# A change to a kernel

A Trainium2 kernel in Tile. Each change is traced through the code before it is run; then its result is given, and at the end why.

## The inputs

From the reference program:

~~~python
D_MODEL = 1024
BATCH = 1
SEQ = 512
DEPTH = 2
DEC_BATCH = 8
DEC_SEQ = 1
PAST_LEN = 4096
PAGE_SIZE = 128
N_AB = (DEPTH + 1) // 2
N_C = DEPTH // 2
D_S5 = D_MODEL // 2
S5_GROUP = 16
S5_GROUPS = D_S5 // S5_GROUP
S5_STATE = 64
D_HG = D_MODEL // 2
HG_DK = 128
HG_HEADS = D_HG // HG_DK
HG_DV = D_HG // HG_HEADS
HG_CHUNK = 16
D_AB_IN = D_S5 + 4 * D_HG
D_CONF = D_MODEL
CONF_W = 31
N_MEM = 256
X_HEADS = 4
X_HEAD_DIM = D_MODEL // X_HEADS
D_FF = ((8 * D_MODEL // 3 + 127) // 128) * 128
FFN_W = 3
EPS = 1e-6
N_NORMS = 7
NG_MIX_PRE, NG_MIX_POST, NG_X_PRE, NG_X_POST, NG_FFN_PRE, NG_FFN_POST, NG_MEM = range(N_NORMS)
kernel_name = 'hybrid_s5_hgrn2_conformer_decoder_step'
~~~

The reference program's inputs, by name, type and shape:

~~~text
x_prompt: float32 [1, 512, 1024]
x_sample: float32 [8, 1, 1024]
cache_mem_k: float32 [2, 8, 256, 4, 256]
cache_mem_v: float32 [2, 8, 256, 4, 256]
state_s5_re: float32 [1, 8, 32, 64]
state_s5_im: float32 [1, 8, 32, 64]
state_hgrn: float32 [1, 8, 4, 128, 128]
state_conf: float32 [1, 8, 30, 1024]
state_ffn: float32 [2, 8, 2, 2816]
mem_prompt: float32 [1, 256, 1024]
norm_gains: float32 [2, 7, 1024]
w_ab_in: float32 [1, 1024, 2560]
w_ab_out: float32 [1, 1024, 1024]
s5_lambda_re: float32 [1, 32, 64]
s5_lambda_im: float32 [1, 32, 64]
s5_b_re: float32 [1, 32, 64, 16]
s5_b_im: float32 [1, 32, 64, 16]
s5_c_re: float32 [1, 32, 16, 64]
s5_c_im: float32 [1, 32, 16, 64]
s5_d: float32 [1, 512]
s5_log_dt: float32 [1, 32]
s5_w_glu: float32 [1, 512, 512]
s5_b_glu: float32 [1, 512]
hg_lb_logits: float32 [1, 512]
hg_gnorm: float32 [1, 512]
w_conf_in: float32 [1, 1024, 2048]
conf_dw: float32 [1, 31, 1024]
conf_dw_b: float32 [1, 1024]
conf_ln_g: float32 [1, 1024]
conf_ln_b: float32 [1, 1024]
w_conf_out: float32 [1, 1024, 1024]
w_xq: float32 [2, 1024, 1024]
w_xk: float32 [2, 1024, 1024]
w_xv: float32 [2, 1024, 1024]
w_xo: float32 [2, 1024, 1024]
w_ffn_in: float32 [2, 1024, 5632]
ffn_dw: float32 [2, 3, 2816]
ffn_dw_b: float32 [2, 2816]
w_ffn_out: float32 [2, 2816, 1024]
~~~

## The kernel

This version passes the check below. Parts that the changes do not touch are left out, as marked.

~~~python
import math
from contextlib import ExitStack
import numpy as np
import concourse.bass as bass
import concourse.tile as tile
from concourse import mybir
F32 = mybir.dt.float32
F32R = mybir.dt.float32r
I32 = mybir.dt.int32
AF = mybir.ActivationFunctionType
ALU = mybir.AluOpType
AX = mybir.AxisListType
PSUM = bass.MemoryType.PSUM
DRAM = bass.MemoryType.DRAM
P = 128
D = 1024
KC = D // P
LP = 512
NB = 8
NT = LP + NB
# ... lines 21 to 26 left out
RF = ()
RC = ()
CUT0 = (2, 1)
CUTC = (2, 1)
CUTQ = (0, 1)
CUTF = (2, 1)
GW = (10, 11, 12, 13, 14)
HGRN = (('t', 0), ('L', (0, 1, 2, 3)), 0, ('L', (0, 1, 2, 3)), ('s', 0), ('t', 1), ('q', 0), 1, ('L', (0, 1, 2, 3)), ('s', 1), 2, ('q', 1), ('L', (0, 1, 2, 3)), ('t', 2), ('s', 2), ('q', 2), ('L', (0, 1, 2, 3)), ('L', (0, 1, 2, 3)), ('M',), ('o', 0), ('t', 3), ('L', (0, 1, 2, 3)), ('s', 3), ('q', 3), ('K', 0), 3, ('V', 0), ('K', 1), ('K', 2), ('V', 1), ('o', 2), ('N', 0), ('N', 1), 4, ('K', 3), ('V', 2), 5, ('V', 3), ('N', 2), ('N', 3), ('R',))
MEMN = (-1, -1, -1, -1)
MEMG = ((0, 1, 2, 3), ())
CPAIR = (1, 3)
NE = "VG"
# ... lines 39 to 46 stand in the diff
ATT = 'p0 p1 s7 t0 m0 p2 t1 b0 b1 v0 b2 b3 p3 t2 b4 b5 t3 b6 b7 f0 v1'
DIRECT1 = 4
POOL_X = (3, 6, 7)
NPART = 6
DEPTH = 2
NM = 256
XH = 4
NFF = 22
QUARTERS = ((0, 6), (6, 12), (12, 17), (17, 22))
CW = 31
EPS = 1e-6
NG = 32
TS5 = 8
NK5 = LP // TS5
U5 = NK5 + 2 * NB
H5 = NK5 + NB
# ... lines 63 to 65 left out
def _cols(n):
    a = _col[0]
    _col[0] += n
    return a
PC_G = _cols(DEPTH * 7 * KC)
PC_D = _cols(4)
PC_BG = _cols(4)
PC_LB = _cols(4)
PC_GN = _cols(4)
PC_CW = _cols(CW * KC)
PC_CB = _cols(KC)
PC_LG = _cols(KC)
PC_LNB = _cols(KC)
PC_FW = _cols(DEPTH * 3 * NFF)
PC_FB = _cols(DEPTH * NFF)
# ... lines 81 to 87 stand in the diff
NSLAB = 21
def trunk(ctx, tc, I, O, dbg=None):
    nc = tc.nc
    V, A, G, T = nc.vector, nc.scalar, nc.gpsimd, nc.tensor
    const = ctx.enter_context(tc.tile_pool(name="const", bufs=1))
    xres = ctx.enter_context(tc.tile_pool(name="xres", bufs=1))
    slabs = ctx.enter_context(tc.tile_pool(name="slabs", bufs=NSLAB))
    wpool = ctx.enter_context(tc.tile_pool(name="wpool", bufs=3))
    small = ctx.enter_context(tc.tile_pool(name="small", bufs=4))
    psA = ctx.enter_context(tc.tile_pool(name="psA", bufs=3, space=PSUM))
    psB = ctx.enter_context(tc.tile_pool(name="psB", bufs=2, space=PSUM))
    def slab(name, dt=F32, n=NT):
        return slabs.tile([P, n], dt, tag="slab", name=name)
# ... lines 101 to 104 left out
    def pa(name):
        return psA.tile([P, 1024], F32, tag="pa", name=name)
    def pb(name):
        return psB.tile([P, 512], F32, tag="pb", name=name)
    def act(out, in_, f, **kw):
        A.activation(out, in_, f, **kw)
    def preload(f, src):
        t = small.tile([P, 1], F32, tag="tab", name="tab", bufs=1)
        act(t, src[:, 0:1], f, scale=0.0, bias=eps)
    def tt(e, out, a, b, op):
        e.tensor_tensor(out, a, b, op=op)
    def stt(out, in0, s, in1, op0, op1):
        V.scalar_tensor_tensor(out, in0, s, in1, op0=op0, op1=op1)
    def ts(e, out, in0, s1, s2, op0, op1=None):
        if op1 is None:
            e.tensor_scalar(out, in0, s1, None, op0=op0)
        else:
            e.tensor_scalar(out, in0, s1, s2, op0=op0, op1=op1)
    MUL, ADD, SUB = ALU.mult, ALU.add, ALU.subtract
# ... lines 124 to 132 left out
    tmask = cst[:, 393:401]
    qmask = cst[:, 401:409]
    sign = cst[:, 409:410]
    xt = xres.tile([P, KC, NT], F32, name="x")
    x = [xt[:, c] for c in range(KC)]
# ... lines 138 to 140 left out
    def pcol(base, c):
        return par[:, base + c:base + c + 1]
    def raw_w(src, nk=KC, n=P):
        raw = wpool.tile([P, nk, n], F32, tag="wraw", name="wraw", bufs=3)
        nc.sync.dma_start(raw, src)
        return raw
    def load_w(src, lo_eng=None, nk=KC, n=P, pool=None):
        raw = wpool.tile([P, nk, n], F32, tag="wraw", name="wraw", bufs=3)
        nc.sync.dma_start(raw, src)
        hi, lo = [], []
        step = nk if pool else (nk + 1) // 2
        for k0 in range(0, nk, step):
            m = min(step, nk - k0)
# ... lines 154 to 158 left out
            act(h, raw[:, k0:k0 + m], AF.Copy)
            tt(lo_eng or V, w, raw[:, k0:k0 + m], f32(h), SUB)
# ... lines 161 to 163 left out
    def mm(ps, w, acts, hvs=(0, 1), last=True, first=True):
        wh, wl = w
        n = len(acts)
        for k, (hi, lo) in enumerate(acts):
            for i, (a, b) in enumerate(((wh, hi), (wh, lo), (wl, hi))):
                for hv in hvs:
                    o, _, m = HALVES[hv]
                    T.matmul(ps[:, o:o + m], a[k], b[hv],
# ... lines 172 to 174 left out
    def project_first(acts, ws, raw=(), nrm=None, cut=0):
        pss = [pa("pf") for _ in ws]
        if nrm is not None:
            nrm.gather()
        for part in (slice(0, 2), slice(2, None)):
# ... lines 180 to 187 left out
        for i in raw:
            t = slab("raw")
# ... lines 190 to 192 left out
    def column_sums(accs, hv, issued=None):
        m = HALVES[hv][2]
        b = pb("pcs")
# ... lines 196 to 200 left out
    def rstd(accs, n, hv, y, s_, issued=None):
        y, s_ = halves(y)[hv], halves(s_)[hv]
        rstd_of(column_sums(accs, hv, issued), n, y, s_)
    def rstd_of(ps, n, y, s_):
        act(y, ps, AF.Abs_reciprocal_sqrt, scale=1.0 / n, bias=eps)
        act(s_, y, AF.Square, scale=math.sqrt(0.5 / n))
        stt(s_, ps, n * EPS, s_, ADD, MUL)
        V.scalar_tensor_tensor(y, s_, 1.5, y, op0=SUB, op1=MUL, reverse0=True)
# ... lines 209 to 229 left out
    def half_split(src, g, name, hv, lo_eng=None):
# ... lines 231 to 238 left out
    def split(src, g, name, lo_eng=None):
# ... lines 240 to 263 left out
    def out_proj(w_of, acts, l, kind, nxt, first=(), part=None, also={}):
        s = Sum(KC)
        part = part or {}
        ys = [part[n] if n in part else slab("y") for n in range(KC)]
# ... lines 268 to 280 left out
        for n in range(KC - TAIL):
            ps = first[n] if n < len(first) else mm(pa("po"), load(n), inputs(n))
            sq = slab("sqy")
            evac(n, ps, sq, ys[n], slice(0, NT))
# ... lines 285 to 288 left out
    def tail(ns, ys, s, load, inputs, evac, nxt):
        ws = [load(n) for n in ns]
        sqs = [slab("sqy") for _ in ns]
        for hv in range(2):
            _, c0, m = HALVES[hv]
            for i, n in enumerate(ns):
                ps = mm(pa("pt"), ws[i], inputs(n), (hv,))
                evac(n, ps, sqs[i], ys[n], slice(c0, c0 + m))
# ... lines 297 to 302 left out
    class Boundary:
# ... lines 304 to 307 left out
        def half(self, hv, ys, s):
            if hv == 0:
                self.rp, self.rs = slab("rstd"), slab("rs")
            _, c0, m = HALVES[hv]
            cs = slice(c0, c0 + m)
            for c in POOL_X:
                act(ys[c][:, cs], ys[c][:, cs], AF.Copy, scale=self.gains[c])
# ... lines 315 to 347 left out
    def mixer0(nxt):
        nc.sync.dma_start(par[:, :PC_D], I["par"][:, :PC_D])
        wu = []
        def load_x(c, n, hv):
            _, c0, m = HALVES[hv]
            nc.sync.dma_start(xt[:, c:c + n, c0:c0 + m], I["xT"][:, c:c + n, c0:c0 + m])
        for step in START:
            if isinstance(step, int):
                wu.append(load_w(I["w_ab_in"][step]))
            else:
                load_x(*step)
        nc.sync.dma_start(cst, I["cst"])
        nc.sync.dma_start(par[:, PC_D:], I["par"][:, PC_D:])
        nrm = Norm(0, G_MIX_PRE)
        xs = nrm.xs
        for hv in range(2):
            for c in range(KC):
                nrm.piece(c, hv)
        def perm(ap):
            return ap.rearrange("p (s k) -> p k s", s=TS5)
        def nat(ap):
            return ap.rearrange("p (k s) -> p k s", s=TS5)
        ya = [None] * 4
        yb = [None] * 4
        with ExitStack() as es:
# ... lines 373 to 383 stand in the diff
            PW = s5.tile([P, 2, 9, 16], F32, name="PW")
# ... lines 385 to 391 stand in the diff
            cm2 = s5.tile([P, 4, 16], F32, name="cm2")
            def cmul(e, o_r, o_i, a_r, a_i, b_r, b_i, t1, t2):
                tt(e, t1, a_r, b_r, MUL)
                tt(e, t2, a_i, b_i, MUL)
                tt(e, o_r, t1, t2, SUB)
                tt(e, t1, a_r, b_i, MUL)
                tt(e, t2, a_i, b_r, MUL)
                tt(e, o_i, t1, t2, ADD)
            def powers(W):
                for n in (1, 2, 4):
                    bc = [W[:, i, n, :][:, None, :].to_broadcast([P, n, 16]) for i in range(2)]
# ... lines 403 to 405 left out
            ei_ = s5.tile([P, 16], I32, name="expi")
            def exp_vec(out, a, n, r_, y):
                ts(V, r_, a, -87.0, 88.0, ALU.max, ALU.min)
                ts(V, n, r_, 1.0 / math.log(2.0), 12582912.0, MUL, ADD)
                ts(V, n, n, -12582912.0, None, ADD)
                stt(r_, n, -0.693359375, r_, MUL, ADD)
                stt(r_, n, 2.12194440e-4, r_, MUL, ADD)
                ts(V, y, r_, 1.0 / math.factorial(8), 1.0 / math.factorial(7), MUL, ADD)
                tt(V, y, y, r_, MUL)
                for k in range(6, 0, -1):
                    stt(y, y, 1.0 / math.factorial(k), r_, ADD, MUL)
                ts(V, n, n, 127.0, 8388608.0, ADD, MUL)
                V.tensor_copy(ei_, n)
                stt(out, y, 1.0, ei_.bitcast(F32), ADD, MUL)
            def s5_powers():
                lr, li, ldt = sp[:, S_LR:S_LR + 16], sp[:, S_LI:S_LI + 16], sp[:, S_DT:S_DT + 16]
                dt, mag, th, n, q, z, den, w = pt_
                exp_vec(dt, ldt, n, q, z)
                tt(V, w, lr, dt, MUL)
                exp_vec(mag, w, n, q, z)
                tt(V, th, li, dt, MUL)
                big = 12582912.0
                ts(V, n, th, 1.0 / (2 * math.pi), big, MUL, ADD)
                ts(V, n, n, -big, None, ADD)
                c1 = float(np.float32(6.28125))
                c2 = float(np.float32(2 * math.pi - c1))
                c3 = float(np.float32(2 * math.pi - c1 - c2))
                stt(th, n, -c1, th, MUL, ADD)
                stt(th, n, -c2, th, MUL, ADD)
                stt(th, n, -c3, th, MUL, ADD)
                pi_f = float(np.nextafter(np.float32(math.pi), np.float32(0)))
                ts(V, th, th, pi_f, -pi_f, ALU.min, ALU.max)
                ts(V, n, th, -1.0, None, MUL)
                tt(V, n, n, th, ALU.max)
                ts(V, n, n, -1.0, math.pi / 2, MUL, ADD)
                act(q, th, AF.Sin)
                act(z, n, AF.Sin)
                G.memset(PW[:, 0, 0, :], 1.0)
                G.memset(PW[:, 1, 0, :], 0.0)
                G.memset(PA[:, 0, 0, :], 1.0)
                G.memset(PA[:, 1, 0, :], 0.0)
                ar, ai = PW[:, 0, 1, :], PW[:, 1, 1, :]
                tt(V, ar, mag, z, MUL)
                tt(V, ai, mag, q, MUL)
                tt(V, den, lr, lr, MUL)
                tt(V, w, li, li, MUL)
                tt(V, den, den, w, ADD)
                V.reciprocal(den, den)
                ts(V, w, ar, -1.0, None, ADD)
                tt(V, q, w, lr, MUL)
                tt(V, z, ai, li, MUL)
                tt(V, q, q, z, ADD)
                tt(V, q, q, den, MUL)
                tt(V, z, ai, lr, MUL)
                tt(V, w, w, li, MUL)
                tt(V, z, z, w, SUB)
                tt(V, z, z, den, MUL)
                er = q[:, :, None].to_broadcast([P, 16, 16])
                ei = z[:, :, None].to_broadcast([P, 16, 16])
                def v(o):
                    return sp[:, o:o + 256].rearrange("p (j c) -> p j c", c=16)
                b1 = s5.tile([P, 16, 16], F32, tag="sop", name="b1", bufs=NSOP)
                b2 = s5.tile([P, 16, 16], F32, tag="sop", name="b2", bufs=NSOP)
                cmul(V, BB[:, 0], BB[:, 1], er, ei, v(S_BR), v(S_BI), b1, b2)
                powers(PW)
                for i in range(2):
# ... lines 472 to 488 stand in the diff
                full = [P, 8, 16, 8]
                pr = [PR[:, i, js, :][:, :, None, :].to_broadcast(full) for i in range(2)]
                bb = [BB[:, i, js, :][:, :, :, None].to_broadcast(full) for i in range(2)]
                t = sop([P, 8, 16, 8], "tX")
                tt(V, X[0], pr[0], bb[0], MUL)
                tt(V, t, pr[1], bb[1], MUL)
                tt(V, X[0], X[0], t, SUB)
                tt(V, X[1], pr[0], bb[1], MUL)
                tt(V, t, pr[1], bb[0], MUL)
                tt(V, X[1], X[1], t, ADD)
                M = [sop([P, 8, P], f"M{i}") for i in range(2)]
                for i in range(2):
                    ps = pa("pM")
# ... lines 502 to 568 stand in the diff
                for i in range(2):
                    ps = pa("pS")
                    pv = ps.rearrange("p (b n) -> p b n", b=2)[:, :, :4 * H5].rearrange(
                        "p b (j n) -> p b j n", n=H5)
                    for j in range(8):
                        for g2 in range(2):
                            T.matmul(pv[g2 * 64:g2 * 64 + 64, j // 4, j % 4, :],
                                     M[i][:, j, g2 * 64:g2 * 64 + 64], Us[hf, 2 * j + g2][:, 0:H5],
                                     start=True, stop=True)
                    for b in range(2):
                        j0 = hf * 8 + b * 4
                        dst = W[:, i].rearrange("p q (j b) -> p j b q", b=8)[:, j0:j0 + 4]
                        src = pv[:, b, :, NB:].rearrange("p j (b q) -> p j b q", q=8)
                        if i:
                            V.tensor_copy(dst, src)
                        else:
                            act(dst, src, AF.Copy)
                        act(Ws[:, i, j0:j0 + 4, :], pv[:, b, :, 0:NB], AF.Copy)
            def s5_scan():
                Wv = W.rearrange("p i q (j b) -> p i q j b", b=8)
# ... lines 589 to 592 left out
                nai = s5.tile([P, 16], F32, name="nai")
                ts(V, nai, a8i, -1.0, None, MUL)
                t1 = s5.tile([P, 2, 16, 8], F32, name="t1")
                t2 = s5.tile([P, 2, 16, 8], F32, name="t2")
                for q in range(1, 8):
                    hp = Wv[:, :, q - 1]
                    tt(V, t1, hp, a8r[:, None, :, None].to_broadcast(f4), MUL)
                    tt(V, t2[:, 0], hp[:, 1], nai[:, :, None].to_broadcast(f3), MUL)
                    tt(V, t2[:, 1], hp[:, 0], a8i[:, :, None].to_broadcast(f3), MUL)
                    tt(V, t1, t1, Wv[:, :, q], ADD)
                    tt(V, Wv[:, :, q], t1, t2, ADD)
                B = s5.tile([P, 2, 9, 16], F32, name="Bs")
                G.memset(B[:, :, 0, :], 0.0)
                V.tensor_copy(B[:, :, 1, :], Wv[:, :, 7, :, 0])
                b8r, b8i = PA[:, 0, 8, :], PA[:, 1, 8, :]
                nbi = s5.tile([P, 16], F32, name="nbi")
                ts(V, nbi, b8i, -1.0, None, MUL)
                for b in range(1, 8):
                    hp = B[:, :, b, :]
                    tt(V, t1[:, :, :, 0], hp, b8r[:, None, :].to_broadcast([P, 2, 16]), MUL)
                    tt(V, t2[:, 0, :, 0], hp[:, 1], nbi, MUL)
                    tt(V, t2[:, 1, :, 0], hp[:, 0], b8i, MUL)
                    tt(V, t1[:, :, :, 0], t1[:, :, :, 0], Wv[:, :, 7, :, b], ADD)
                    tt(V, B[:, :, b + 1, :], t1[:, :, :, 0], t2[:, :, :, 0], ADD)
                nc.sync.dma_start(O["p_s5"], B[:, :, 8, :])
                f7 = [P, 7, 8, 8]
                Hsts = []
                for hf in range(2):
                    js = slice(hf * 8, hf * 8 + 8)
                    Hs = sop([P, 2, 8, H5], "Hs")
# ... lines 623 to 643 stand in the diff
                a1 = [PW[:, i, 1, :][:, :, None].to_broadcast([P, 16, 8]) for i in range(2)]
                sh = s5.tile([P, 2, 16, NB], F32, name="shs")
# ... lines 646 to 675 stand in the diff
            def s5_split(z):
                t = s5.tile([P, 2, NT], F32R, tag="sop", name="zsp", bufs=NSOP)
                act(t[:, 0], z, AF.Copy)
                tt(V, t[:, 1], z, f32(t[:, 0]), SUB)
                zsp.append((halves(t[:, 0]), halves(t[:, 1])))
            def s5_glu(n):
                ps = mm(pa("pg"), load_w(I["w_glu"][n], nk=4), zsp)
                g = zs[n]
                act(ps, ps, AF.Sigmoid, bias=pcol(PC_BG, n))
                tt(V, g, g, ps, MUL)
                ya[n] = [], []
                for hv in range(2):
                    hi, lo = xslab("yah", hv), xslab("yal", hv)
                    gp = perm(g[:, :LP])[:, hv * 32:hv * 32 + 32]
                    act(nat(hi[:, :256]), gp, AF.Copy)
                    if hv:
                        act(hi[:, 256:], g[:, LP:], AF.Copy)
                    tt(V, nat(lo[:, :256]), gp, nat(f32(hi[:, :256])), SUB)
                    if hv:
                        tt(V, lo[:, 256:], g[:, LP:], f32(hi[:, 256:]), SUB)
                    ya[n][0].append(hi)
                    ya[n][1].append(lo)
            lbt = const.tile([P, 4, 4], F32, name="lbt")
            def lower_bound():
                lg = par[:, PC_LB:PC_LB + 4]
                m_, e_, lb, om = (lbt[:, i] for i in range(4))
                ts(V, m_, lg, 1.0, None, MUL)
                tt(V, e_, lg, m_, SUB)
# ... lines 704 to 706 left out
                tt(V, lb, e_, e_, SUB)
                ts(V, om, lb, -1.0, 1.0, MUL, ADD)
            hz = {}
            def block(h, i):
                ps = mm(pa("ph"), load_w(I["w_ab_in"][4 + 4 * i + h], G if 4 * h + i in GW else V), xs)
                z = slab(("hq", "hf", "hv", "hg")[i])
                tt(V, z, ps, r, MUL)
                if i == 0:
                    act(z, z, AF.Silu)
                elif i != 2:
                    act(z, z, AF.Sigmoid)
                if i == 1:
                    ts(G, z, z, lbt[:, 3, h:h + 1], lbt[:, 2, h:h + 1], MUL, ADD)
                hz.setdefault(h, {})[i] = z
            todo = [(h, i) for h in range(HH) for i in range(4)]
# ... lines 722 to 727 stand in the diff
                in_u(pu[n])
            s5_powers()
            lower_bound()
            in_u(mm(pa("pu"), load_w(I["w_ab_in"][3]), xs))
# ... lines 732 to 745 stand in the diff
                s5_out(c)
            for z in zs:
                s5_split(z)
            for n in range(4):
                s5_glu(n)
        with ExitStack() as es:
            hg = es.enter_context(tc.tile_pool(name="hg", bufs=1))
            mk = hg.tile([P, 4, P], I32, name="mk")
            nc.sync.dma_start(mk, I["hmask"])
            def hslab(name):
                return hg.tile([P, LP], F32, tag="hsl", name=name, bufs=14)
            def ch(c):
                return slice(c * P, (c + 1) * P)
# ... lines 759 to 761 left out
            def prepare(h):
                q, f, v, og = (hz[h][i] for i in range(4))
                S0[h] = hg.tile([P, NB, P], F32, tag="S0", name="S0", bufs=2)
                nc.sync.dma_start(S0[h], I["hgS"][:, h])
                k[h] = hg.tile([P, NT], F32, tag="hk", name="hk", bufs=4)
                ts(G, k[h], f, -1.0, 1.0, MUL, ADD)
                pt = pb("pvt")
                for c in range(4):
                    T.transpose(pt[:, ch(c)], v[:, ch(c)], ident)
# ... lines 771 to 777 left out
                ps = pb("pat")
                scores(h, ps, q)
                tt(V, v4(att[h]), v4(ps), ident[:, None, :].to_broadcast([P, 4, P]), MUL)
            def scores(h, ps, qq):
                for c in range(4):
                    T.matmul(ps[:, ch(c)], k[h][:, ch(c)], qq[:, ch(c)], start=True, stop=True)
            sv = {}
            def s_turn(h):
                q, f, v, og = (hz[h][i] for i in range(4))
                pst = pb("pst")
                T.transpose(pst[0:NB, 0:P], v[:, LP:NT], ident)
                T.transpose(pst[0:NB, P:2 * P], k[h][:, LP:NT], ident)
# ... lines 790 to 792 left out
                for b in range(NB):
                    act(vd[:, b], vs[:, 0], AF.Copy, scale=bmask[0:NB, b:b + 1])
                sv[h] = vs, vd
            def s_state(h):
                f, (vs, vd) = hz[h][1], sv[h]
                pv = pa("pvs")
                for j in range(2):
                    T.matmul(pv[:, j * 512:j * 512 + 512], vs[:, 1], vd[:, 4 * j:4 * j + 4, :],
                             start=True, stop=True)
                for b in range(NB):
                    stt(S0[h][:, b, :], S0[h][:, b, :], f[:, LP + b:LP + b + 1], pv[:, b * P:(b + 1) * P],
                        MUL, ADD)
                nc.sync.dma_start(O["s_hgrn"][:, h], S0[h])
            def s_query(h):
                if h % 2 == 0:
                    sv["pq"] = pa("phs")
                o = 32 * (h % 2)
                for j in range(2):
                    T.matmul(sv["pq"][o:o + 32, j * 512:j * 512 + 512], hz[h][0][:, NT - 32:NT],
# ... lines 812 to 815 left out
                tt(V, m, sv["pq"][0:64].rearrange("p (b n) -> p b n", b=NB),
                   qmask[0:64, :, None].to_broadcast([64, NB, P]), MUL)
                os_ = hg.tile([64, P], F32, tag="vs", name="os", bufs=2)
                V.tensor_reduce(os_, m.rearrange("p b n -> p n b"), axis=AX.X, op=ADD)
                sv["os"] = os_
            def s_out(h):
                pst = pb("pst")
                T.transpose(pst[:, 0:64], sv["os"], ident[0:64, 0:64])
                for i in range(2):
                    act(hz[h + i][0][:, LP:], pst[:, 32 * i + 24:32 * i + 32], AF.Copy)
            def levels(hs):
                fo = 0
                far = {}
                for lev in range(7):
                    hh = 1 << lev
                    nb = LP // (2 * hh)
                    for i, h in enumerate(hs):
                        if lev < 3:
                            ps = pb("pat")
                            scores(h, ps, Q[h])
                        elif lev == 3:
                            if i % 2 == 0:
                                pfar = pa("pfar")
                            far[h] = ps = pfar[:, i % 2 * 512:i % 2 * 512 + 512]
                            scores(h, ps, Q[h])
                        else:
                            ps = far[h]
                            for c in range(4):
                                for s0 in range(0, P, 2 * hh):
                                    a = c * P + s0
                                    T.matmul(ps[s0:s0 + hh, a + hh:a + 2 * hh], k[h][:, a:a + hh],
                                             Q[h][:, a + hh:a + 2 * hh], start=True, stop=True, tile_position=(0, s0))
                        if lev < 3:
                            V.copy_predicated(v4(att[h]), mk[:, lev][:, None, :].to_broadcast([P, 4, P]), v4(ps))
                        elif lev == 6:
                            V.copy_predicated(v4(att[h]), mk[:, 3][:, None, :].to_broadcast([P, 4, P]), v4(ps))
# ... lines 852 to 877 left out
            def values(h):
                S = St[h]
                po = pb("pho")
# ... lines 881 to 932 left out
    def mixer1(bd, nxt, kvp, hs, mem):
        nrm, xs = bd.nrm, bd.nrm.xs
        l = 1
        with ExitStack() as es:
            cf = es.enter_context(tc.tile_pool(name="cf", bufs=1))
            cw = par[:, PC_CW:PC_CW + CW * KC].rearrange("p (c j) -> p c j", j=CW)
            us, cs = [], [None] * KC
# ... lines 940 to 952 left out
                c = cs[n] = cf.tile([P, NT], F32, tag="cc", name="cc", bufs=KC)
# ... lines 954 to 1053 left out
    def mem_rstd(acc):
        pm = pb("pms")
        T.matmul(pm[:, :NM], ones, acc[:, :NM], start=True, stop=True)
        y, s_ = slab("mr", n=NM), slab("ms", n=NM)
        act(y, pm[:, :NM], AF.Abs_reciprocal_sqrt, scale=1.0 / D, bias=eps)
        act(s_, y, AF.Square, scale=math.sqrt(0.5 / D))
        stt(s_, pm[:, :NM], D * EPS, s_, ADD, MUL)
        ms = const.tile([P, NM], F32, name="mrs")
        V.scalar_tensor_tensor(ms, s_, 1.5, y, op0=SUB, op1=MUL, reverse0=True)
        mrs.append(ms)
    def mem_piece(l, i, mt, out, pool=None):
        c = 2 * i
        m2 = mt.rearrange("p (c n) -> p c n", c=2)
        tt(G if i in MEMG[l] else V, m2, m2, mrs[0][:, None, :].to_broadcast([P, 2, NM]), MUL)
# ... lines 1068 to 1074 left out
        for j in range(2):
            ci = slice(j * NM, (j + 1) * NM)
# ... lines 1077 to 1110 left out
    def memory_v(l, m, kvp, out):
        out += [kvp.tile([P, 2, D], F32R, tag=t, name=t) for t in ("Vh", "Vl")]
        Vh, Vl = out
        for nh in range(2):
            ps = pa("pvv")
            for kp in range(4):
                src = I["w_xv"][l, nh, kp]
# ... lines 1118 to 1139 left out
    def attention(bd, l, kv, ap, nxt, spare=None):
# ... lines 1141 to 1174 left out
        def s_softmax():
# ... lines 1176 to 1179 left out
            p = ap.tile([P, NM], F32, tag="sp", name="sp")
# ... lines 1181 to 1187 left out
            for bq in range(2):
                pms.append([])
                for mt_ in range(2):
# ... lines 1191 to 1196 left out
                    src = pt[:, mt_ * P:mt_ * P + P].rearrange("p (i n) -> p n i", n=32)
# ... lines 1198 to 1211 left out
        def s_finish(pso):
            o = ap.tile([P, NM], F32, tag="sp", name="so")
# ... lines 1214 to 1217 left out
            for h in range(XH):
                for dc in range(2):
                    src = pt[:, dc * P + 32 * h:dc * P + 32 * h + NB]
# ... lines 1221 to 1242 left out
        def p_turn(p, PTh, PTl, half):
# ... lines 1244 to 1249 left out
            pv = pt.rearrange("p (a n) -> p a n", n=P)
# ... lines 1251 to 1306 left out
    def ffn(bd, l, groups, extra, nxt, also=None):
        nrm, xs = bd.nrm, bd.nrm.xs
        with ExitStack() as es:
# ... lines 1310 to 1316 left out
            def hist_ops():
                tt(G, hist, st[:, 0], fw[:, 0, :, None].to_broadcast([P, NFF, NB]), MUL)
                tt(G, h2, st[:, 1], fw[:, 1, :, None].to_broadcast([P, NFF, NB]), MUL)
# ... lines 1320 to 1323 left out
            wi = lambda f: load_w(I["w_ffn_in"][l, f], G)
            def branch(f, pa_, pb_):
                a = slab("fa")
                tt(V, a, pa_, r, MUL)
                G.tensor_copy(ftail[:, f, :], a[:, LP - 2:])
                c = slab("fc")
                act(c, a, AF.Identity, scale=fw[:, 2, f:f + 1], bias=pcol(PC_FB + l * NFF, f))
                stt(c[:, 1:LP], a[:, 0:LP - 1], fw[:, 1, f:f + 1], c[:, 1:LP], MUL, ADD)
                stt(c[:, 2:LP], a[:, 0:LP - 2], fw[:, 0, f:f + 1], c[:, 2:LP], MUL, ADD)
# ... lines 1333 to 1339 left out
                tt(V, lo, c, f32(hi), SUB)
                return halves(hi), halves(lo)
            for ti, (f0, f1) in enumerate(groups):
                hs = []
                for f in range(f0, f1):
                    if f == 0:
# ... lines 1346 to 1348 left out
                        hs.append(branch(0, *p0[:2]))
                    else:
                        pa_ = p0[2] if f == 1 else mm(pa("pfa"), wi(f), xs)
                        pb_ = mm(pa("pfb"), wi(NFF + f), xs)
                        hs.append(branch(f, pa_, pb_))
                load = lambda n, p=None: load_w(I["w_ffn_out"][l, n, :, f0:f1, :], nk=f1 - f0, pool=p)
                if ti < len(groups) - 1:
                    for n in range(KC):
                        ps = mm(pa("pfo"), load(n), hs)
                        if ti == 0:
                            ys[n] = slab("fy")
# ... lines 1360 to 1368 left out
                for n in range(KC - FTAIL):
                    sq = slab("sqy")
                    evac(n, mm(pa("pfo"), load(n), hs), sq, ys[n], slice(0, NT))
# ... lines 1372 to 1375 left out
    def q_loads(l):
        return [lambda n=n: load_w(I["w_xq"][l, n], G if LG[1][n] else V) for n in range(3)]
    def ffn_loads(l):
        return [lambda n=n, e=e: load_w(I["w_ffn_in"][l, n], G if e else V) for n, e in zip((0, NFF, 1), LG[2])]
# ... lines 1380 to 1389 left out
    b3 = Boundary(gains(0, G_FFN_POST), 1, G_MIX_PRE, [lambda n=n, e=e: load_w(I["w_conf_in"][n], G if e else V) for n, e in zip((KC, 0, KC + 1), LG[0])])
# ... lines 1391 to 1404 left out
def _blocks(w):
    k, n = w.shape
    return np.ascontiguousarray(w.reshape(k // P, P, n // P, P).transpose(2, 1, 0, 3))
def _pack(a):
    return a.reshape(-1, P).T
def _inputs(inp):
    f = {k: np.asarray(v) for k, v in inp.items()}
    r = {}
    x = np.concatenate([f["x_prompt"].reshape(LP, D), f["x_sample"].reshape(NB, D)], 0)
    r["xT"] = np.ascontiguousarray(x.T.reshape(KC, P, NT).transpose(1, 0, 2))
    r["memT"] = np.ascontiguousarray(f["mem_prompt"][0].T.reshape(KC, P, NM).transpose(1, 0, 2))
    r["par"] = np.ascontiguousarray(np.concatenate([
        _pack(f["norm_gains"]), _pack(f["s5_d"]), _pack(f["s5_b_glu"]), _pack(f["hg_lb_logits"]),
        _pack(f["hg_gnorm"]),
        f["conf_dw"][0].T.reshape(KC, P, CW).transpose(1, 0, 2).reshape(P, KC * CW),
        _pack(f["conf_dw_b"]), _pack(f["conf_ln_g"]), _pack(f["conf_ln_b"]), _pack(f["ffn_dw"]),
        _pack(f["ffn_dw_b"])], axis=1))
    def gp(a):
        return a.reshape((16, P) + a.shape[2:])
    lr, li = gp(f["s5_lambda_re"][0]).T, gp(f["s5_lambda_im"][0]).T
    ldt = gp(np.broadcast_to(f["s5_log_dt"][0][:, None], (NG, 64))).T
# ... lines 1426 to 1444 stand in the diff
    c[:, 256:384] = 1.0
    c[:NB, 384:392] = np.eye(NB, dtype=np.float32)
    c[:, 392] = EPS
    c[:, 393:401] = np.arange(P)[:, None] % 8 <= np.arange(8)[None, :]
    c[:, 409] = np.where(np.arange(P) < 64, 1.0, -1.0)
    c[:, 401:409] = np.arange(P)[:, None] % 32 == 24 + np.arange(8)[None, :]
    r["cst"] = c
    s, t = np.arange(P)[:, None], np.arange(P)[None, :]
    m = np.zeros((P, 4, P), np.int32)
    for i in range(3):
        h = 1 << i
# ... lines 1456 to 1458 left out
    r["hgS"] = np.ascontiguousarray(f["state_hgrn"][0].transpose(2, 1, 0, 3))
    r["stc"] = np.ascontiguousarray(f["state_conf"][0].reshape(NB, CW - 1, KC, P).transpose(3, 2, 1, 0))
    r["stf"] = np.ascontiguousarray(f["state_ffn"].reshape(DEPTH, NB, 2, NFF, P).transpose(4, 0, 2, 3, 1))
    r["cK"] = np.ascontiguousarray(
        f["cache_mem_k"].reshape(DEPTH, 2, 4, NM, KC, P).transpose(0, 4, 1, 5, 2, 3))
    r["cV"] = np.ascontiguousarray(f["cache_mem_v"].reshape(DEPTH, NB, NM, D))
# ... lines 1465 to 1467 left out
    for n in ("w_xq", "w_xk", "w_xo", "w_ffn_in", "w_ffn_out"):
        r[n] = np.stack([_blocks(f[n][l]) for l in range(DEPTH)])
    r["w_xv"] = np.ascontiguousarray(
        f["w_xv"].reshape(DEPTH, 4, 2, P, 2, 512).transpose(0, 4, 1, 3, 2, 5))
# ... lines 1472 to 1478 left out
def _build(nc, arrays, dbg=None):
    I = {k: nc.dram_tensor(k, v.shape, mybir.dt.from_np(v.dtype), kind="ExternalInput").ap()
         for k, v in arrays.items()}
    O = {k: nc.dram_tensor("o_" + k, s, F32, kind="ExternalOutput").ap() for k, s in _OUTS.items()}
    with tile.TileContext(nc, schedule_with_timeline_sim=True) as tc, ExitStack() as ctx:
        trunk(ctx, tc, I, O, dbg)
def _results(g):
    y = g["yT"].transpose(1, 0, 2).reshape(D, NT).T
    p5 = g["p_s5"].transpose(1, 2, 0).reshape(2, 1, 1, NG, 64)
    s5 = g["s_s5"].transpose(1, 3, 2, 0).reshape(2, 1, NB, NG, 64)
    pf = g["ffn_t"][:, :, :, 0:2].transpose(1, 3, 2, 0).reshape(DEPTH, 1, 2, NFF * P)
    sf = np.concatenate([
        g["s_ffn0"].transpose(1, 3, 2, 0).reshape(DEPTH, NB, 1, NFF * P),
        g["ffn_t"][:, :, :, 2:].transpose(1, 3, 2, 0).reshape(DEPTH, NB, 1, NFF * P)], axis=2)
    out = (
        y[:LP].reshape(1, LP, D), y[LP:].reshape(NB, 1, D), p5[0], p5[1],
        g["p_hgrn"].transpose(1, 0, 2).reshape(1, 1, HH, P, P),
        g["p_conf"].transpose(2, 1, 0).reshape(1, 1, CW - 1, D), pf,
        g["mem_k"].transpose(0, 3, 2, 1).reshape(DEPTH, 1, NM, XH, 256),
        g["mem_v"].reshape(DEPTH, 1, NM, XH, 256), s5[0], s5[1],
        g["s_hgrn"].transpose(2, 1, 0, 3).reshape(1, NB, HH, P, P),
        g["s_conf"].transpose(3, 2, 1, 0).reshape(1, NB, CW - 1, D), sf)
    return tuple(np.ascontiguousarray(a) for a in out)
# ... lines 1502 to 1509 left out
~~~

## The check

Each version is built for the chip and then run in the instruction-level simulator with its race detector on. The run must end, and the outputs must be finite and agree with the reference within bounds. A version can fail by a data race, a semaphore race, a deadlock, NaN or inf, wrong values, a read of memory that it has not written, or a refusal by the build. The simulator fills memory that was never written with NaN and refuses most reads of bytes that still belong to an earlier tile. Tile gives a tile its slot at its first write; tiles of one tag take their slots in the order in which the code first writes them, while other ready work may be reordered; a deadlock over slots is found when the kernel is built.

## Change 1, to the kernel above

~~~diff
--- before.py
+++ after.py
@@ -39,8 +39,8 @@
 LG = ((0, 0, 0), (0, 0, 0), (0, 1, 1))
 POOL_TAPS = {1: 31, 4: 31, 6: 15}
 CSTEP = 13
-FILL = (4, 6)
-NSOP = 9
+FILL = (4, 9)
+NSOP = 7
 START = (0, (0, 2, 0), 1, (2, 2, 0), (4, 4, 0), 2, (0, 4, 1), (4, 4, 1))
 CVP = (0, 1, 0, 1, 0, 1, 0, 1, 0, 1, 0, 1, 0, 0, 0, 1)
 SAFTER = ((), (), (), (0, 1), (2, 3), (4,), (5,), (6,))
@@ -81,7 +81,7 @@
 NPAR = _col[0]
 _col[0] = 0
 S_LR, S_LI, S_DT = _cols(16), _cols(16), _cols(16)
-S_BR, S_BI, S_CA, S_CB = _cols(256), _cols(256), _cols(512), _cols(512)
+S_BR, S_BI, S_CR, S_CI = _cols(256), _cols(256), _cols(256), _cols(256)
 S_H0 = _cols(256)
 NS5P = _col[0]
 NCONST = 256 + 128 + 8 + 1 + 8 + 8 + 1
@@ -373,11 +373,19 @@
             s5 = es.enter_context(tc.tile_pool(name="s5", bufs=1))
             dram = es.enter_context(tc.tile_pool(name="s5d", bufs=1, space=DRAM))
             us = []
+            ud = dram.tile([512, LP], F32, name="ud")
+            uds = dram.tile([512, NB], F32, name="uds")
+            yd = dram.tile([512, LP], F32, name="yd")
+            yds = dram.tile([512, NB], F32, name="yds")
+            kd = dram.tile([2, 16, 16, 256], F32, name="kd")
             def in_u(ps):
                 u = slab("u")
                 tt(V, perm(u[:, :LP])[:, 0:32, :], nat(ps[:, 0:256]), nat(r[:, 0:256]), MUL)
                 tt(V, perm(u[:, :LP])[:, 32:64, :], nat(ps[:, 256:512]), nat(r[:, 256:512]), MUL)
                 tt(V, u[:, LP:], ps[:, 512:520], r[:, LP:], MUL)
+                f0 = len(us) * P
+                nc.sync.dma_start(ud[f0:f0 + P, :], u[:, :LP])
+                nc.sync.dma_start(uds[f0:f0 + P, :], u[:, LP:])
                 us.append(u)
             sp = s5.tile([P, NS5P], F32, name="sp")
             nc.sync.dma_start(sp, I["s5p"])
@@ -385,7 +393,7 @@
             PA = s5.tile([P, 2, 9, 16], F32, name="PA")
             PR = s5.tile([P, 2, 16, 8], F32, name="PR")
             PO = s5.tile([P, 2, 16, 8], F32, name="PO")
-            POs = s5.tile([P, 2, 2, 16, 8], F32, name="POs")
+            Ut = s5.tile([P, NG, U5], F32, name="U")
             BB = s5.tile([P, 2, 16, 16], F32, name="BB")
             pt_ = [s5.tile([P, 16], F32, name=f"pt{i}") for i in range(8)]
             cm1 = s5.tile([P, 4, 16], F32, name="cm1")
@@ -472,17 +480,15 @@
                     V.tensor_copy(PA[:, i, 1, :], PW[:, i, 8, :])
                     for s_ in range(TS5):
                         G.tensor_copy(PR[:, i, :, s_], PW[:, i, 7 - s_, :])
-                        G.tensor_copy(PO[:, i, :, s_], PW[:, i, s_ + 1, :])
+                        G.tensor_copy(PO[:, i, :, s_], PW[:, i, TS5 - s_, :])
                 powers(PA)
-                for d in range(2):
-                    for g2 in range(2):
-                        nc.sync.dma_start(POs[d * 64:d * 64 + 64, :, g2], PO[g2 * 64:g2 * 64 + 64])
-                ts(G, sp[:, S_CA:S_CA + 512], sp[:, S_CA:S_CA + 512], sign, None, MUL)
             ops = {}
             def sop(shape, name):
                 return s5.tile(shape, F32, tag="sop", name=name, bufs=NSOP)
-            TPt = [xt.rearrange("p c n -> p (c n)")[:, h * 2048:(h + 1) * 2048].rearrange(
-                "p (g c t) -> p g c t", g=16, c=16) for h in range(2)]
+            xf = xt.rearrange("p c n -> p (c n)")
+            TPt = [xf[:, h * 2048:(h + 1) * 2048].rearrange("p (g c t) -> p g c t", g=16, c=16)
+                   for h in range(2)]
+            c_r, c_n = (sp[:, o:o + 256].rearrange("p (j c) -> p j c", c=16) for o in (S_CR, S_CI))
             def s5_ops(hf):
                 js = slice(hf * 8, hf * 8 + 8)
                 X = [sop([P, 8, 16, 8], f"X{i}") for i in range(2)]
@@ -502,67 +508,56 @@
                     for j in range(8):
                         T.transpose(ps[:, j * P:(j + 1) * P], X[i][:, j].rearrange("p c s -> p (c s)"), ident)
                     act(M[i].rearrange("p j n -> p (j n)"), ps, AF.Copy)
-                cbd = sop([P, 2, 8, 32], "cbd")
-                nc.sync.dma_start(cbd, I["s5c"][:, :, js])
-                ts(G, cbd[:, 1], cbd[:, 1], -1.0, 0.0, MUL, ADD)
-                pk = pb("pK")
+                pk = pa("pK")
                 for j in range(8):
-                    for i in range(2):
-                        T.matmul(pk[:, j * 32:j * 32 + 32], X[i][:, j].rearrange("p c s -> p (c s)"), cbd[:, i, j],
-                                 start=i == 0, stop=i == 1)
+                    for g2 in range(2):
+                        gp = slice(g2 * 64, g2 * 64 + 64)
+                        o = g2 * 512 + j * 16
+                        for i in range(2):
+                            T.matmul(pk[:, o:o + 16], X[i][gp, j].rearrange("p c s -> p (c s)"),
+                                     (c_r, c_n)[i][gp, hf * 8 + j], start=i == 0, stop=i == 1)
                 KT = s5.tile([P, 256], F32, tag="KT", name="KT", bufs=1)
-                act(KT, pk[:, :256], AF.Copy)
-                return M, KT
-            def s5_toeplitz(hf, KT):
-                for tq in range(2):
+                act(KT.rearrange("p (j g c) -> p g j c", g=2, c=16),
+                    pk.rearrange("p (g n) -> p g n", g=2)[:, :, :128].rearrange("p g (j c) -> p g j c", c=16), AF.Copy)
+                nc.scalar.dma_start(kd[hf, :, 0:8, :], KT)
+                return M
+            def s5_zero():
+                z = slab("kz")
+                G.memset(z[:112, :256], 0.0)
+                for hf in range(2):
+                    nc.sync.dma_start(kd[hf, :, 8:15, :], z[:112, :256])
+            def s5_toeplitz(hf):
+                for q in range(2):
                     raw = sop([P, 4, 256], "kts")
-                    G.memset(raw[96:P], 0.0)
-                    for t4 in range(4):
-                        sh = 7 - (tq * 4 + t4)
-                        nc.sync.dma_start(raw[0:P - sh, t4], KT[sh:P])
-                    for t4 in range(4):
-                        t8 = tq * 4 + t4
-                        act(TPt[hf][:, :, :, t8], raw[:, t4].rearrange("p (g c) -> p g c", c=16), AF.Copy,
-                            scale=tmask[:, t8:t8 + 1])
+                    k0 = kd[hf]
+                    src = bass.AP(k0.tensor, k0.offset + q * 1024, [[4096, 16], [256, 8], [1, 1024]])
+                    nc.sync.dma_start(raw.rearrange("p t n -> p (t n)"), src)
+                    act(TPt[hf][:, :, :, q * 4:q * 4 + 4], raw.rearrange("p t (g c) -> p g c t", c=16), AF.Copy)
             def s5_E(hf):
                 js = slice(hf * 8, hf * 8 + 8)
                 full = [P, 8, 16, 8]
-                E = []
-                for g2 in range(2):
-                    po = [POs[:, i, g2, js, :][:, :, None, :].to_broadcast(full) for i in range(2)]
-                    cc = [sp[:, o:o + 512].rearrange("p (g j c) -> p g j c", g=2, c=16)[:, g2, js, :, None]
-                          .to_broadcast(full) for o in (S_CA, S_CB)]
-                    e, t = sop([P, 8, 16, 8], f"E{g2}"), sop([P, 8, 16, 8], "tE")
-                    tt(G, e, po[0], cc[0], MUL)
-                    tt(G, t, po[1], cc[1], MUL)
-                    tt(G, e, e, t, SUB)
-                    E.append(e)
+                po = [PO[:, i, js, :][:, :, None, :].to_broadcast(full) for i in range(2)]
+                cr, cn = (c[:, js][:, :, :, None].to_broadcast(full) for c in (c_r, c_n))
+                E = [sop(full, f"E{i}") for i in range(2)]
+                t = sop(full, "tE")
+                tt(V, E[0], cr, po[0], MUL)
+                tt(V, t, cn, po[1], MUL)
+                tt(V, E[0], E[0], t, ADD)
+                tt(V, E[1], cn, po[0], MUL)
+                tt(V, t, cr, po[1], MUL)
+                tt(V, E[1], E[1], t, SUB)
                 return E
-            ud = dram.tile([512, LP], F32, name="ud")
-            uds = dram.tile([512, NB], F32, name="uds")
-            yd = dram.tile([512, LP], F32, name="yd")
-            yds = dram.tile([512, NB], F32, name="yds")
             Us = {}
-            def by_pos(t, hf):
-                return t[hf * 256:hf * 256 + 256, :].rearrange("(g c) (s k) -> (c s) g k", c=16, s=TS5)
-            def by_chan(t, hf):
-                return t[hf * 256:hf * 256 + 256, :].rearrange("(g c) b -> c g b", c=16)
             def s5_u(hf):
-                for q in range(2):
-                    f0 = (hf * 2 + q) * P
-                    nc.sync.dma_start(ud[f0:f0 + P, :], us[hf * 2 + q][:, :LP])
-                    nc.sync.dma_start(uds[f0:f0 + P, :], us[hf * 2 + q][:, LP:])
-                for g0 in range(0, 16, 6):
-                    n = min(6, 16 - g0)
-                    gs = slice(g0, g0 + n)
-                    U = slab("U", n=6 * U5).rearrange("p (g n) -> p g n", g=6)[:, :n]
-                    G.memset(U[:, :, 0:NB], 0.0)
-                    G.memset(U[:, :, NB + NK5:U5], 0.0)
-                    nc.sync.dma_start(U[:, :, NB:NB + NK5], by_pos(ud, hf)[:, gs])
-                    nc.sync.dma_start(U[7:P:8, :, 0:NB], by_chan(uds, hf)[:, gs])
-                    nc.sync.dma_start(U[0:P:8, :, NB + NK5:U5], by_chan(uds, hf)[:, gs])
-                    for g in range(n):
-                        Us[hf, g0 + g] = U[:, g]
+                gs = slice(hf * 16, hf * 16 + 16)
+                rows = slice(hf * 256, hf * 256 + 256)
+                nc.sync.dma_start(Ut[:, gs, NB:NB + NK5],
+                                  ud[rows].rearrange("(g c) (s k) -> (c s) g k", c=16, s=TS5))
+                samp = uds[rows].rearrange("(g c) b -> c g b", c=16)
+                nc.sync.dma_start(Ut[7:P:8, gs, 0:NB], samp)
+                nc.sync.dma_start(Ut[0:P:8, gs, NB + NK5:U5], samp)
+                for g in range(16):
+                    Us[hf, g] = Ut[:, hf * 16 + g]
             W = s5.tile([P, 2, 8, 128], F32, name="W")
             Ws = s5.tile([P, 2, 16, NB], F32, name="Ws")
             def s5_inputs(hf, M):
@@ -623,21 +618,16 @@
                     Hv = Hs[:, :, :, :NK5].rearrange("p i j (b q) -> p i q j b", q=8)
                     Bv = [B[:, i, 0:8, js].rearrange("p b j -> p j b")[:, None].to_broadcast(f7) for i in range(2)]
                     Pv = [PA[:, i, 1:8, js][:, :, :, None].to_broadcast(f7) for i in range(2)]
-                    m = [sop([P, 2, 7, 8, 8], f"m{i}") for i in range(2)]
-                    for k in range(2):
-                        tt(V, m[0][:, k], Pv[k], Bv[k], MUL)
-                        tt(V, m[1][:, k], Pv[k], Bv[1 - k], MUL)
                     h0 = sp[:, S_H0:S_H0 + 256].rearrange("p (i j b) -> p i j b", i=2, b=NB)[:, :, js, :]
                     act(Hs[:, :, :, NK5:], h0, AF.Copy)
                     for i in range(2):
                         act(Hv[:, i, 0], B[:, i, 0:8, js].rearrange("p b j -> p j b"), AF.Copy)
-                        tt(V, m[i][:, 0], m[i][:, 0], m[i][:, 1], ADD if i else SUB)
-                        tt(V, Hv[:, i, 1:8], m[i][:, 0], Wv[:, i, 0:7, js], ADD)
-                    Hst = sop([P, 2, 8, H5], "Hst")
-                    for i in range(2):
-                        for g2 in range(2):
-                            nc.sync.dma_start(Hst[i * 64:i * 64 + 64, g2], Hs[g2 * 64:g2 * 64 + 64, i])
-                    Hsts.append(Hst)
+                        m = sop([P, 2, 7, 8, 8], f"m{i}")
+                        tt(V, m[:, 0], Pv[0], Bv[i], MUL)
+                        tt(V, m[:, 1], Pv[1], Bv[1 - i], MUL)
+                        tt(V, m[:, 0], m[:, 0], m[:, 1], ADD if i else SUB)
+                        tt(V, Hv[:, i, 1:8], m[:, 0], Wv[:, i, 0:7, js], ADD)
+                    Hsts.append(Hs)
                 return Hsts, t1, t2
             def s5_state(t1, t2):
                 h0 = sp[:, S_H0:S_H0 + 256].rearrange("p (i j b) -> p i j b", i=2, b=NB)
@@ -646,30 +636,37 @@
                 cmul(V, sh[:, 0], sh[:, 1], h0[:, 0], h0[:, 1], a1[0], a1[1], t1[:, 0], t1[:, 1])
                 tt(V, sh, sh, Ws, ADD)
                 nc.sync.dma_start(O["s_s5"], sh)
-            def s5_emit(hf, Hst, E):
+            def s5_emit(hf, Hs, E):
                 Y = sop([P, 16, H5], "Y")
                 for gq in range(2):
                     ps = pa("pY")
                     pv = ps.rearrange("p (b n) -> p b n", b=2)[:, :, :4 * H5].rearrange(
                         "p b (g n) -> p b g n", n=H5)
-                    for g8 in range(8):
-                        g = gq * 8 + g8
-                        j, g2 = divmod(g, 2)
-                        o = pv[:, g2, g8 // 2, :]
-                        T.matmul(o, E[g2][:, j].rearrange("p c t -> p (c t)"), Hst[:, g2, j, :], start=True, stop=False)
-                        T.matmul(o, TPt[hf][:, g].rearrange("p c t -> p (c t)"), Us[hf, g][:, NB:U5],
-                                 start=False, stop=True)
+                    for g4 in range(4):
+                        j = gq * 4 + g4
+                        for i in range(2):
+                            for g2 in range(2):
+                                gp = slice(g2 * 64, g2 * 64 + 64)
+                                T.matmul(pv[:, g2, g4, :], E[i][gp, j].rearrange("p c t -> p (c t)"),
+                                         Hs[gp, i, j, :], start=i == 0, stop=False)
+                        for g2 in range(2):
+                            g = 2 * j + g2
+                            T.matmul(pv[:, g2, g4, :], TPt[hf][:, g].rearrange("p c t -> p (c t)"), Us[hf, g][:, NB:U5],
+                                     start=False, stop=True)
                     for b in range(2):
                         act(Y[:, gq * 8 + b:gq * 8 + 8:2, :], pv[:, b], AF.Copy)
-                nc.sync.dma_start(by_pos(yd, hf), Y[:, :, 0:NK5])
-                nc.sync.dma_start(by_chan(yds, hf), Y[0:P:8, :, NK5:H5])
+                rows = slice(hf * 256, hf * 256 + 256)
+                nc.sync.dma_start(yd[rows].rearrange("(g c) (t k) -> (c t) g k", c=16, t=TS5), Y[:, :, 0:NK5])
+                nc.sync.dma_start(yds[rows].rearrange("(g c) b -> c g b", c=16), Y[7:P:8, :, NK5:H5])
             zs = []
             def s5_out(c):
                 y = sop([P, NT], "y5")
                 u = us[c]
                 nc.sync.dma_start(y[:, :LP], yd[c * P:(c + 1) * P, :])
                 nc.sync.dma_start(y[:, LP:], yds[c * P:(c + 1) * P, :])
-                stt(u, u, pcol(PC_D, c), y, MUL, ADD)
+                us_, ys_ = (v[:, :LP].rearrange("p (s k) -> p s k", s=TS5) for v in (u, y))
+                stt(us_, us_, pcol(PC_D, c), ys_[:, ::-1, :], MUL, ADD)
+                stt(u[:, LP:], u[:, LP:], pcol(PC_D, c), y[:, LP:], MUL, ADD)
                 act(u, u, AF.Gelu_apprx_tanh)
                 zs.append(u)
             zsp = []
@@ -722,6 +719,10 @@
             def fill(n):
                 for _ in range(n):
                     block(*todo.pop(0))
+            s5_zero()
+            G.memset(Ut[:, :, 0:NB], 0.0)
+            G.memset(Ut[:, :, NB + NK5:U5], 0.0)
+            ts(G, sp[:, S_CI:S_CI + 256], sp[:, S_CI:S_CI + 256], -1.0, None, MUL)
             pu = project_first(xs, wu, (), nrm, CUT0)
             r = nrm.r
             for n in range(3):
@@ -732,14 +733,15 @@
             fill(FILL[0])
             s5_u(0)
             s5_u(1)
+            M = [s5_ops(hf) for hf in range(2)]
             for hf in range(2):
-                M, KT = s5_ops(hf)
-                s5_inputs(hf, M)
-                s5_toeplitz(hf, KT)
+                s5_inputs(hf, M[hf])
+                s5_toeplitz(hf)
+            E = [s5_E(hf) for hf in range(2)]
             fill(FILL[1])
             Hsts, t1, t2 = s5_scan()
             for hf in range(2):
-                s5_emit(hf, Hsts[hf], s5_E(hf))
+                s5_emit(hf, Hsts[hf], E[hf])
             s5_state(t1, t2)
             fill(len(todo))
             for c in range(4):
@@ -1426,19 +1428,10 @@
     def bp(a):
         return gp(a).transpose(1, 0, 2).reshape(P, 256)
     cr, ci = f["s5_c_re"][0].transpose(0, 2, 1), f["s5_c_im"][0].transpose(0, 2, 1)
-    def stacked(a, b):
-        return np.concatenate([a, b], 1).reshape(16, 2, P, 16).transpose(2, 1, 0, 3).reshape(P, 512)
     def hp(a):
         return gp(a.transpose(1, 2, 0)).transpose(1, 0, 2).reshape(P, P)
-    def blockdiag(c):
-        o = np.zeros((2, 64, 16, 2, 16), np.float32)
-        v = c.reshape(16, 2, 64, 16)
-        for g in range(2):
-            o[g, :, :, g, :] = v[:, g].transpose(1, 0, 2)
-        return o.reshape(P, 16, 32)
-    r["s5c"] = np.ascontiguousarray(np.stack([blockdiag(cr), blockdiag(ci)], 1))
     r["s5p"] = np.ascontiguousarray(np.concatenate([
-        lr, li, ldt, bp(f["s5_b_re"][0]), bp(f["s5_b_im"][0]), stacked(cr, ci), stacked(ci, cr),
+        lr, li, ldt, bp(f["s5_b_re"][0]), bp(f["s5_b_im"][0]), bp(cr), bp(ci),
         hp(f["state_s5_re"][0]), hp(f["state_s5_im"][0])], axis=1))
     c = np.zeros((P, NCONST), np.float32)
     c[:, 0:P] = np.eye(P, dtype=np.float32)
~~~

### Trace

1. The hunks, in order.
- `FILL` becomes (4, 9); `NSOP` falls from 9 to 7 slots of tag `sop`.
- `S_CA`, `S_CB` (512 columns each) become `S_CR`, `S_CI` (256 each).
- DRAM tiles move up, `kd` [2,16,16,256] is new; `in_u` stores `ud`, `uds`.
- `POs` goes; `Ut` [128,32,80] arrives.
- `PO` holds powers in reverse; the `POs` DMAs and the sign scaling go; `c_r`, `c_n` are new views.
- `s5_ops`: `pk` moves to `pa`, with 64-row matmuls; `KT` goes to `kd`; new `s5_zero`; `s5_toeplitz` reads `kd` by a hand-built pattern; `s5_E` on V; `s5_u` fills `Ut`.
- `s5_scan`: `m` is taken per `i`; `Hst` and its DMAs go.
- `s5_emit`: row-tiled matmuls, interleaved over `g2`; sample rows 7::8; `s5_out` reads `y` reversed.
- Zeroing and negation are issued before `project_first`.
- Driver: both `s5_ops`, both `s5_E` hoisted.
- Host: `s5c` goes, `bp(cr)`, `bp(ci)` are packed.

2. Do seven `sop` slots suffice? First writes, in code order:
- `b1`, `b2` are freed after `cmul`.
- `s5_ops(0)`: X0, tX, X1, M0, M1: five live. `s5_ops(1)`: its X0 and tX make seven. X1 waits on tX of hf 0, whose readers need only X0, X1 of hf 0. Its M tiles wait on the X tiles of hf 0, freed by transposes and `pk` matmuls issued earlier.
- `kts`: four M live at most, freed by `s5_inputs`, which needs only `Ut` and `pa`. Each `raw` is freed by one `act`.
- E(0): E0, tE, E1; E(1) likewise. Four E tiles stay until `s5_emit`.
- Scan, hf 0: four E, Hs, m0, m1 = 7. hf 1: Hs takes a freed `m` slot (six long-lived), m0 takes the seventh, m1 waits for m0. m0's last reader is `tt(V, Hv[:, i, 1:8], m[:, 0], ...)`, which does not need m1.
- Emit 0: six held, Y is the seventh. It frees two E and one Hs. `y5`, then four `zsp`, fit.

No tile waits on a later one. The peak is exactly 7.

3. SBUF growth per partition: `Ut` adds 32·80·4 = 10240 B. The largest `sop` tile is 4608 B (Hs 2·8·72·4, Y 16·72·4), so two slots fewer save 9216 B. `sp` loses 2048 B and `POs` 2048 B. The net is −3072 B.

4. Slab tag, 21 slots. Before: four `u`, six `U`, and ten blocks before the emit. Now: four `u` and thirteen blocks, since the six `U` slabs are gone; `kz` is freed after two DMAs. All 16 blocks were already live with `u` by `s5_out`, so the peak does not rise. The body of `Norm` is left out.

5. `kd` coverage. The element offset within `kd[hf]` is c·4096 + row·256. `KT` partition (c, s) goes to rows 0..7; `z[:112, :256]` (112 = 16·7) goes to rows 8..14. Row 15 is never written. The read pattern `[[4096,16],[256,8],[1,1024]]` at `q*1024` gives partition (c, s), block t4, the row s + 4q + t4. For q=0, s=0: rows 0..3. For q=1, s=7: rows 11..14, ending at offset 1024 + 1792 + 1023 = 3839 < 3840. Row 15 is not read. Overlapping source rows are allowed: the Trainium skill, "DMA: Bandwidth & Descriptors", says a source may repeat. The pattern is built on `k0.tensor`, the DRAM pool tile, so its read follows the traced writes of that tile.

6. Toeplitz values. `PR[s]` = a^(7−s), so row r of `kd` is the kernel at lag 7−r. Column t' holds row s+t'. With output time t = 7−t', the lag is 7−s−t' = t−s, and s > t falls in the zero rows. This replaces `tmask`. `PO[t']` = `PW[8−t']` = a^(t+1); indices 8..1 lie within 9. Both terms use the reversed order, and `ys_[:, ::-1, :]` undoes it: position s reads t' = 7−s.

7. Samples. Columns `NB+NK5:U5` carry the sample input at s=0, so lag 0 is t' = 7, where `PO` = a^1. `Y[7:P:8, ...]` picks those partitions. Columns `0:NB` keep the input at s=7 for the state. The memsets of both ranges come before the partial DMAs, and the middle range is fully written by `s5_u`.

8. Signs. `c_n` = −ci after the in-place `ts`, which is issued once, after the `sp` DMA. K = Xr·cr + Xi·cn = Re(C·X). E0 = cr·pr + cn·pi = Re(C·p). E1 = cn·pr − cr·pi = −Im(C·p). Y = E0·Hr + E1·Hi = Re(C·p·h). `bp(cr)` takes (32,64,16) to partition (g2, state), column (j, c), the layout of `BB`. `KT` columns come out as (j, g, c), group 2j+g2, matching `TPt`.

9. `pK` banks. The Trainium skill, "PSUM — Partial Sum Buffer", states that different row tiles must not write one bank at once, and that a start clears the written-bits of the whole bank. `o = g2 * 512 + j * 16` puts row tile 0 in bank 0 (columns 0..127) and row tile 64 in bank 1 (512..639). Each group's two matmuls finish before the next start in that bank. The `act` reads `[:, :, :128]` of each bank, all written. `pa` tiles are drained in order.

10. `pY` accumulation. For one `g4`: bank 0 start, bank 1 start, bank 0 add, bank 1 add, then one Toeplitz matmul per bank. One group is open per bank, and the start for `g4`+1 comes after the stop. Columns: `g4`=0 is 0..71, `g4`=3 is 216..287, under 512.

11. `pY` row tiles. Bank 0 is written by rows 0..63, then by a full 128-row matmul, then by rows 0..63 again. Bank 1 is written by rows 64..127 and the full matmul. Do two row tiles write one bank together? The two 64-row tiles never share a bank, by `pv[:, g2, g4, :]`. The full matmul covers the rows of either tile, so it is not a disjoint tile running beside it. The Trainium skill, "TensorE: Matmul & The Clock Gate", states that matmuls start and end in program order. Both operands are sliced by `gp`, so their start partitions agree at 0 or 64, and the output starts at partition 0.

12. Removed waits and moved accesses.
- `Hs` is now read directly by T: its `:NK5` part is written by the `act` for q=0 and the `tt` for q 1..7, and `NK5:` by the `h0` copy, for both `i`.
- For `i`=0, m = Pr·Br − Pi·Bi; for `i`=1, Pr·Bi + Pi·Br.
- `len(us)` is 0..3 at the store, so rows 0..511 of `ud` are covered before `s5_u`.
- `TPt` overwrites `xt` as before; tracked on the same tile.
- `fill(4)` and `fill(9)` leave 3 of 16 blocks.
- `js` is still used in `s5_ops` for `PR`, `BB`. The input list at lines 1465–1478 is left out.

13. Legality of new operands. The `act` into `TPt` has three free dims on both sides. The V ops in `s5_E` have three free dims, with SBUF inputs starting at partition 0. The reversed `stt` input has two free dims, step −64 along the partition. The DMAs are plain fp32 copies with contiguous last dims. The `Ut` and `yd` patterns have the earlier form with 16 groups: 2048 runs of 256 B, far under the descriptor limit.

14. Weighing. No certain fault was found: slots peak at 7 without a cycle, space shrinks, and the reversed order is consistent from `kd` to `s5_out`. The riskiest new access is the hand-built read of `kd`, closed by `kd[hf, :, 8:15, :]` covering up to row 14. Next come the mixed row-tile writes in `pY`, kept apart by bank. The forecast is a pass, with a build refusal or a reported bank conflict as the remaining risks.

Verdict before the run: it passes the check (chance of passing: 66 in 100).

### Result

The version passed the check.

## Why change 1 passed

A near version failed with a data race:

~~~text
PsumBankConflict: PSUM bank conflict (core 0): PE WRITE(pK_936) and the earlier PE WRITE(pK_936) both use PSUM bank 6, partitions 0-31, and nothing orders them: the earlier instruction is PE instruction #406 and engine PE is only synchronized with PE instructions through #340. PSUM collision: two Tensor Engine matmuls from different row tiles (stationary operands at SBUF partitions 0 and 64, tiling mode 64x128) write the same PSUM bank quadrant (partitions 0-127 and 0-127) without ordering. The PE array runs different row tiles of one tiling mode concurrently; on trn2 this is NRT error 1004 (PSUM_COLLISION) at 4 or more fp32 columns per matmul and silently wrong sums at 1-2 columns.
[cut]
~~~

From that version to this one:

~~~diff
--- before.py
+++ after.py
@@ -509,14 +509,15 @@
                         T.transpose(ps[:, j * P:(j + 1) * P], X[i][:, j].rearrange("p c s -> p (c s)"), ident)
                     act(M[i].rearrange("p j n -> p (j n)"), ps, AF.Copy)
-                pk = pb("pK")
+                pk = pa("pK")
                 for j in range(8):
                     for g2 in range(2):
                         gp = slice(g2 * 64, g2 * 64 + 64)
-                        o = j * 32 + g2 * 16
+                        o = g2 * 512 + j * 16
                         for i in range(2):
                             T.matmul(pk[:, o:o + 16], X[i][gp, j].rearrange("p c s -> p (c s)"),
                                      (c_r, c_n)[i][gp, hf * 8 + j], start=i == 0, stop=i == 1)
                 KT = s5.tile([P, 256], F32, tag="KT", name="KT", bufs=1)
-                act(KT, pk[:, :256], AF.Copy)
+                act(KT.rearrange("p (j g c) -> p g j c", g=2, c=16),
+                    pk.rearrange("p (g n) -> p g n", g=2)[:, :, :128].rearrange("p g (j c) -> p g j c", c=16), AF.Copy)
                 nc.scalar.dma_start(kd[hf, :, 0:8, :], KT)
                 return M
~~~

The riskiest place was `pK` in `s5_ops`. The change replaces 128-row matmuls against the block-diagonal `cbd` with 64-row matmuls sliced by `gp`, from partitions 0 and 64. The deciding rule is in the message, and step 9 cites it: two row tiles of one tiling mode run concurrently and must not write the same bank quadrant unordered, even at disjoint columns.

The near version kept `pk = pb("pK")`, one bank of 512 fp32, with `o = j * 32 + g2 * 16`. Both row tiles wrote columns 0..255 of that bank on partitions 0-127. The message reports two PE writes of `pK_936` in bank 6, #406 and a later one, likely neighbouring `g2` = 0 and 1 groups. Each matmul has 16 columns, within the message's range for error 1004 on trn2 (not run on a chip).

The passing version takes `pa("pK")`, two banks, with `o = g2 * 512 + j * 16`: columns 0..127 for rows 0..63, columns 512..639 for rows 64..127. The rearranged `act` restores the (j, g, c) order in `KT`. The original kernel was safe in one bank because it used a single 128-row tile. In `s5_emit`, `pv[:, g2, g4, :]` separates the row tiles by bank in the same way.

The trace in hindsight. The forecast was right. Step 9 decided it, but step 14 left `pK` out of its ranking. One slip: step 12 says "lines 1465–1478 is left out", yet the `w_xq` loop and `w_xv` lines inside that range are printed. The numbers hold: −3072 B, peak 7, offset 3839, columns 216..287, 2048 runs.

Step 5 guessed that Tile tracks the hand-built `kd` pattern; no race was reported. Step 4 rested on the left-out `Norm` and `HH`; the build succeeded. Step 11 leaned on program order, which did not protect `pK` in the near version. The 64-row and 128-row writes into one `pY` bank passed the simulator and are not run on a chip.

To carry over. When a change splits a 128-row matmul into row tiles sliced at partitions 0 and 64, compute the PSUM bank of each tile's output from the tile width and offset. Disjoint columns in one bank do not keep the row tiles apart; separate banks do.
